# A change to a kernel

A Trainium2 kernel in raw Bass. Each change is traced through the code before it is run; then its result is given, and at the end why.

## The inputs

From the reference program:

~~~python
D_MODEL = 2048
BATCH = 1
SEQ = 512
DEPTH = 2
D_MIX = D_MODEL
N_GROUPS = 4
GROUP_W = D_MIX // N_GROUPS
ROPE_THETA = 500000.0
NORM_EPS = 1e-6
Q_BLOCK = 128
RW_HEAD = 64
RW_HEADS = GROUP_W // RW_HEAD
RW_DECAY_LORA = 32
RW_A_LORA = 32
RW_V_LORA = 32
RW_GN_EPS = 64e-5
RW_COLS = 3 * GROUP_W + RW_DECAY_LORA + RW_A_LORA
ML_HEADS = 4
ML_HEAD = GROUP_W // ML_HEADS
ML_CONV = 4
ML_CHUNK = 64
ML_COLS = 4 * GROUP_W + 2 * ML_HEADS
MLA_HEADS = 4
MLA_V = GROUP_W // MLA_HEADS
MLA_NOPE = 128
MLA_ROPE = 64
MLA_QK = MLA_NOPE + MLA_ROPE
MLA_Q_LORA = 384
MLA_KV_LORA = 256
MLA_COLS = MLA_Q_LORA + MLA_KV_LORA + MLA_ROPE
DA_HEADS = 4
DA_V = GROUP_W // DA_HEADS
DA_QK = DA_V // 2
DA_ROT = DA_QK // 4
DA_COLS = 3 * GROUP_W
IN_WIDTHS = (D_MIX, RW_COLS, ML_COLS, MLA_COLS, DA_COLS)
N_IN = sum(IN_WIDTHS)
kernel_name = 'hybrid_rwkv7_mlstm_mla_diffattn_parallel_heads'
~~~

The reference program's inputs, by name, type and shape:

~~~text
x: float32 [1, 512, 2048]
norm_g: float32 [2, 2048]
w_in: float32 [2, 2048, 7944]
w_out: float32 [2, 2048, 2048]
branch_beta: float32 [2, 4]
rw_mu: float32 [2, 1600]
rw_w0: float32 [2, 512]
rw_w_up: float32 [2, 32, 512]
rw_a0: float32 [2, 512]
rw_a_up: float32 [2, 32, 512]
rw_v0: float32 [1, 512]
rw_v_dn: float32 [1, 512, 32]
rw_v_up: float32 [1, 32, 512]
rw_k_k: float32 [2, 512]
rw_k_a: float32 [2, 512]
rw_r_k: float32 [2, 8, 64]
rw_ln_w: float32 [2, 512]
rw_ln_b: float32 [2, 512]
ml_conv_w: float32 [2, 4, 1024]
ml_conv_b: float32 [2, 1024]
ml_i_b: float32 [2, 4]
ml_f_b: float32 [2, 4]
ml_norm_g: float32 [2, 512]
mla_q_norm_g: float32 [2, 384]
mla_kv_norm_g: float32 [2, 256]
mla_w_q_b: float32 [2, 384, 768]
mla_w_kv_b: float32 [2, 256, 1024]
mla_q_g: float32 [2, 192]
mla_k_g: float32 [2, 192]
da_q_g: float32 [2, 64]
da_k_g: float32 [2, 64]
da_lq1: float32 [2, 64]
da_lk1: float32 [2, 64]
da_lq2: float32 [2, 64]
da_lk2: float32 [2, 64]
da_sub_g: float32 [2, 128]
~~~

## The kernel

This version passes the check below. Parts that the changes do not touch are left out, as marked.

~~~python
from contextlib import ExitStack
import math
import numpy as np
import concourse.bass as bass
from concourse import mybir
F32 = mybir.dt.float32
F32R = mybir.dt.float32r
ALU = mybir.AluOpType
ACT = mybir.ActivationFunctionType
AX = mybir.AxisListType.X
P = 128
D, T, DEPTH = 2048, 512, 2
NT = T // P
KT = D // P
G = 512
EPS = 1e-6
GN_EPS = 64e-5
HEADS = 4
# ... lines 19 to 22 left out
Z0 = 0
RW0 = D
RW_COLS = 3 * G + 64
ML0 = RW0 + RW_COLS
MLA0 = ML0 + 4 * G + 8
DA0 = MLA0 + 704
N_IN = DA0 + 3 * G
# ... lines 30 to 49 stand in the diff
                  ("ml_norm_g", 4), ("mla_q_norm_g", 3), ("mla_kv_norm_g", 2), ("mla_q_g", 2),
# ... lines 51 to 54 left out
CONST = {}
# ... lines 56 to 69 left out
def constants():
# ... lines 71 to 113 left out
    for h in range(HEADS):
# ... lines 115 to 119 left out
    put("sel_u4", s4)
# ... lines 121 to 135 stand in the diff
            return ctx.enter_context(nc.sbuf_tensor(name, shape, dt))
        def sem(name):
            return ctx.enter_context(nc.semaphore(name))
        h_hi = sb("h_hi", [P, KT, T], F32R)
        h_lo = sb("h_lo", [P, KT, T], F32R)
        raw = sb("raw", [P, N_RAW, G])
        w_hi = sb("w_hi", [P, N_SPLIT, G], F32R)
        w_lo = sb("w_lo", [P, N_SPLIT, G], F32R)
# ... lines 144 to 148 left out
        stage = sb("stage", [P, 4, T])
        ARENA = 24832
        arena = sb("arena", [P, ARENA])
        def carve(at, *shape):
            n = int(np.prod(shape))
            assert at + n <= ARENA, (at, n)
            v = arena[:, at:at + n]
            if len(shape) == 2:
                v = v.rearrange("p (a b) -> p a b", a=shape[0])
            if len(shape) == 3:
                v = v.rearrange("p (a b c) -> p a b c", a=shape[0], b=shape[1])
            return v
        class Region:
            def __init__(self, at=0):
                self.at = at
# ... lines 164 to 167 left out
        def const(name, region=None, first=0):
            at, n = CONST[name]
            return (always if region is None else region)[:, at - first:at - first + n]
        ps_proj = ctx.enter_context(nc.psum_tensor("ps_proj", [P, 4, 512], F32))
        ps = ctx.enter_context(nc.psum_tensor("ps", [P, 4, 512], F32))
        p_dram = nc.dram_tensor("projected", (4 * NG, P, T), F32, kind="Internal").ap()
        y_dram = nc.dram_tensor("gated", (KT, P, T), F32, kind="Internal").ap()
# ... lines 175 to 182 stand in the diff
        half_w0, half_a0, half_v0 = small[:, 4:8], small[:, 8:12], small[:, 12:16]
# ... lines 184 to 192 left out
        lam_prod = small[:, 29:31]
# ... lines 194 to 209 stand in the diff
                nc.vector.memset(small[:, 0:60], 0.0).then_inc(s_flags, 1)
                nc.vector.memset(half_flag, 0.0).then_inc(s_flags, 1)
                nc.vector.memset(lam_init, 0.8 - 0.6).then_inc(s_flags, 1)
                nc.vector.memset(one_m_lam_init, 1.0 - (0.8 - 0.6)).then_inc(s_flags, 1)
                nc.vector.memset(rows[:], 0.0).then_inc(s_flags, 1)
                dve.wait_ge(s_flags, 6)
        rg = Region()
# ... lines 217 to 250 left out
        rg = Region()
# ... lines 252 to 256 left out
        la_p = carve(la_p_at, NT, T)
# ... lines 258 to 261 left out
        la_v = rg(NT, G)
# ... lines 263 to 265 left out
        la_pt = rg(NT, T)
# ... lines 267 to 271 left out
        cos_da, sin_da = const("cos_da", at_const, ATT_CONST[0]), const("sin_da", at_const, ATT_CONST[0])
# ... lines 273 to 285 stand in the diff
        ml_acc = rg(2, T)
        ml_sil = rg(2, T)
        ml_v = rg(NT, G)
# ... lines 289 to 309 left out
        s_x_scaled = sem("x_scaled")
# ... lines 311 to 319 stand in the diff
        s_proj_copied = sem("proj_copied")
        s_out_done = sem("out_done")
        s_out_added = sem("out_added")
        s_out_kept = sem("out_kept")
        s_x_prefetched = sem("x_prefetched")
        s_z_loaded = sem("z_loaded")
        s_z_tanh = sem("z_tanh")
        s_y_ready = sem("y_ready")
        s_y_kept = sem("y_kept")
# ... lines 329 to 416 left out
        s_da_sums = sem("da_sums")
        s_da_rs_ready = sem("da_rs_ready")
        s_da_qk_ready = sem("da_qk_ready")
        s_da_half = sem("da_half")
# ... lines 421 to 426 left out
        s_raw_loaded = [sem(f"raw_loaded_{s}") for s in range(N_RAW)]
# ... lines 428 to 431 left out
        def steps_of_weights():
# ... lines 433 to 441 stand in the diff
            raw_count[n % N_RAW] += 16 * len(pieces)
            raw_target.append(raw_count[n % N_RAW])
        with nc.Fori(0, DEPTH) as layer:
            with nc.Block() as block:
                @block.sync
                def _(sp):
# ... lines 448 to 489 left out
                    for n, (source, k, pieces) in enumerate(weight_steps):
                        if n >= N_RAW:
                            sp.wait_ge(s_raw_split, n - N_RAW + 1)
                        at = 0
                        for c0, width in pieces:
                            sp.dma_start(raw[:, n % N_RAW, at:at + width],
                                         a[source][layer, k * P:(k + 1) * P, c0:c0 + width]
                                         ).then_inc(s_raw_loaded[n % N_RAW], 16)
                            at += width
                @block.gpsimd
                def _(pool):
                    for n in range(len(weight_steps)):
                        pool.wait_ge(s_raw_loaded[n % N_RAW], raw_target[n])
                        if n >= N_SPLIT:
# ... lines 504 to 511 stand in the diff
                    mm, turn = nc.tensor.matmul, nc.tensor.transpose
                    progress = Progress()
                    def project(steps):
                        for n in steps:
                            g, k = divmod(n, KT)
                            pe.wait_ge(s_raw_split, n + 1)
                            if g == 0:
                                pe.wait_ge(s_h_split, k + 1)
                            for m in range(4):
                                if k == 0 and g:
                                    pe.wait_ge(s_proj_copied, 4 * (g - 1) + m + 1)
                                w1, w2 = w_hi[:, n % N_SPLIT, :], w_lo[:, n % N_SPLIT, :]
                                part = slice(m * P, (m + 1) * P)
                                h1, h2 = h_hi[:, k, :], h_lo[:, k, :]
                                if g in TOKEN_MAJOR:
                                    products = ((h1[:, part], w1), (h1[:, part], w2), (h2[:, part], w1))
                                else:
                                    products = ((w1[:, part], h1), (w1[:, part], h2), (w2[:, part], h1))
                                for j, (lhsT, rhs) in enumerate(products):
                                    last = mm(ps_proj[:, m, :], lhsT, rhs, start=(k == 0 and j == 0),
                                              stop=(k == KT - 1 and j == 2))
                                if k == KT - 1 and m < 3:
                                    last.then_inc(s_proj_done, 1)
# ... lines 535 to 540 stand in the diff
                    mm(ps[:, 1, 0:2], ones[0:64, :], lam_prod[0:64, :], start=True, stop=True
# ... lines 542 to 544 left out
                    for k in range(KT):
# ... lines 546 to 551 left out
                    pe.wait_ge(s_h_split, KT)
# ... lines 553 to 559 left out
                    for hp in range(4):
                        if hp:
                            pe.wait_ge(s_y_ready, hp)
# ... lines 563 to 638 left out
                        for h in range(2):
                            half = slice(64 * h, 64 * h + 64)
                            for i in range(NT):
                                j = 4 * h + i
                                pt = slice(i * P, (i + 1) * P)
# ... lines 644 to 681 left out
                        fill()
# ... lines 683 to 692 stand in the diff
                        mm(ps[:, 0, :], ones, la_sq[:, j, :], start=(j == 0), stop=(j == 2))
# ... lines 694 to 699 left out
                    for i in range(NT):
                        for j in range(2):
                            last = mm(ps[:, i, :], la_in[:, 3 + j, i * P:(i + 1) * P],
                                      la_wkv[:, j, :].rearrange("p (h c) -> p h c", h=HEADS)[:, :, P:2 * P],
                                      start=(j == 0), stop=(j == 1))
# ... lines 705 to 711 stand in the diff
                        last.then_inc(s_probs_turned, 1)
                        fill()
                        pe.wait_ge(s_probs_t_copied, NT * (n + 1))
                        for j in range(NT):
                            last = mm(ps[:, 0, j * P:T], v[:, j, h * P:(h + 1) * P], pt[:, j, j * P:T],
                                      start=(j == 0), stop=(j == NT - 1))
                        last.then_inc(s_pv_done, 1)
                    for h in range(HEADS):
                        if h:
                            pe.wait_ge(s_y_ready, 4 + h)
# ... lines 722 to 741 left out
                        for i in range(NT):
                            qs, ks = slice(i * P, (i + 1) * P), slice(0, (i + 1) * P)
                            mm(ps[:, i, ks], la_q[:, qs], la_k[:, ks], start=True, stop=False)
                            mm(ps[:, i, ks], la_qp[0:64, qs], la_kp[0:64, ks], start=False, stop=False)
# ... lines 746 to 754 stand in the diff
                        last = mm(ps[:, 3, 4 * i:4 * i + 4], ml_gt[0:36, i * P:(i + 1) * P], sel_u4[0:36, :],
# ... lines 756 to 758 left out
                    for h in range(HEADS):
                        if h:
                            pe.wait_ge(s_y_ready, 8 + h)
# ... lines 762 to 781 left out
# ... lines 782 to 789 stand in the diff
                        pe.wait_ge(s_da_squared, h + 1)
                        mm(ps[:, 0, :], bones, da_sq[:, 0, :], start=True, stop=True)
# ... lines 792 to 800 stand in the diff
                                for m in range(2):
                                    half, b = slice(64 * m, 64 * m + 64), 2 * (i % 2) + m
# ... lines 803 to 833 stand in the diff
# ... lines 834 to 837 left out
                    def evacuate(steps):
                        for g in groups_ended(steps):
                            for m in range(4):
                                if m < 3:
                                    act.wait_ge(s_proj_done, 3 * g + m + 1)
                                else:
                                    act.wait_ge(s_split_used, KT * (g + 1))
                                if g:
                                    act.wait_ge(s_stored[m], 16 * g)
# ... lines 847 to 859 stand in the diff
                        act.dma_start(y_dram[tile], yo).then_inc(s_y_kept, 16)
# ... lines 861 to 868 stand in the diff
                    nc.scalar.activation(lam2, ps[:, 1, 0:2], ACT.Exp).then_inc(s_da_lam_exp, 1)
                    act.wait_ge(s_par_ready, 1)
                    for k in range(KT):
                        act.wait_ge(s_x_turned, k + 1)
                        nc.scalar.activation(h_hi[:, k, :], ps[:, k % 4, :], ACT.Copy, scale=col("norm_g", k)).then_inc(s_h_hi_ready, 1)
                    act.dma_start(rw_const, a["const"][:, RW_CONST[0]:RW_CONST[1]]).then_inc(s_rw_first_loaded, 16)
                    act.dma_start(rw_wup[0:32, :], a["rw_w_up"][layer]).then_inc(s_rw_first_loaded, 16)
# ... lines 876 to 882 stand in the diff
                    act.dma_start(rw_v[:, 2:4, 1:T + 1], p_dram[4 * G_V + 2:4 * G_V + 4].rearrange("j p t -> p j t")).then_inc(s_rw_first_loaded, 16)
                    act.dma_start(rw_in[:, 0, 1:T + 1], p_dram[4 * G_R]).then_inc(s_rw_rk_loaded, 16)
                    act.dma_start(rw_in[:, 1, 1:T + 1], p_dram[4 * G_K]).then_inc(s_rw_rk_loaded, 16)
                    act.wait_ge(s_rw_shifted, 1)
                    nc.scalar.activation(rw_lora[0:32, 1:T + 1], rw_lora[0:32, 1:T + 1], ACT.Tanh).then_inc(s_rw_lora_tanh, 1)
                    for hp in range(4):
# ... lines 889 to 891 left out
                        nc.scalar.activation(rw_t[:, 2, :], ps[:, 2, :], ACT.Tanh, scale=0.5, bias=half_v0[:, hp:hp + 1]).then_inc(s_rw_sig_tanh, 1)
# ... lines 893 to 896 left out
                        nc.scalar.activation(rw_wi, rw_c, ACT.Exp, scale=-1.0).then_inc(s_rw_decay_exp, 1)
# ... lines 898 to 901 left out
                        if hp < 3:
                            act.dma_start(rw_in[:, 0, 1:T + 1], p_dram[4 * G_R + hp + 1]).then_inc(s_rw_rk_loaded, 16)
                            act.dma_start(rw_in[:, 1, 1:T + 1], p_dram[4 * G_K + hp + 1]).then_inc(s_rw_rk_loaded, 16)
# ... lines 905 to 913 left out
                        for h in range(2):
                            nc.scalar.activation(rw_x[:, 4 * h:4 * h + 4, :], ps[:, h, :].rearrange("p (i c) -> p i c", i=NT), ACT.Copy).then_inc(s_rw_x_ready, 1)
                        for h in range(2):
                            nc.scalar.activation(rw_abv[:, :, h, 64:P], ps[:, 2 + h, 0:256].rearrange("p (i c) -> p i c", i=NT), ACT.Copy).then_inc(s_rw_x_ready, 1)
# ... lines 918 to 921 left out
                        for h in range(2):
                            act.wait_ge(s_rw_pu_mm, 2 * hp + h + 1)
                            nc.scalar.activation(rw_pu[:, 4 * h:4 * h + 4, :], ps[:, h, :].rearrange("p (i c) -> p i c", i=NT), ACT.Copy).then_inc(s_rw_pu_ready, 1)
                        fill()
                        act.wait_ge(s_rw_local, hp + 1)
                        for q in range(2):
                            nc.scalar.activation(rw_st[:, 1 + q:NCH + 1:2, :], ps[:, q, :].rearrange("p (i s c) -> p i s c", i=NT, s=2)[:, :, 1, :], ACT.Copy).then_inc(s_rw_h_copied, 1)
# ... lines 929 to 934 left out
# ... lines 935 to 948 stand in the diff
                    act.dma_start(la_pe[0:64, :], p_dram[KPE, 0:64]).then_inc(s_la_loaded, 16)
# ... lines 950 to 952 left out
                    link(nc.scalar.activation(la_rs[:, 0, :], ps[:, 0, :], ACT.Ln, scale=1.0 / 384, bias=EPS))
                    link(nc.scalar.activation(la_rs[:, 1, :], ps[:, 1, :], ACT.Ln, scale=1.0 / 256, bias=EPS))
                    nc.scalar.activation(la_rs, la_rs, ACT.Exp, scale=-0.5).then_inc(s_la_rs_ready, 1)
                    fill()
                    for i in range(NT):
                        act.wait_ge(s_la_v_mm, i + 1)
                        nc.scalar.activation(la_v[:, i, :], ps[:, i, :], ACT.Copy).then_inc(s_la_v_copied, 1)
                    fill()
                    def copy_turned(n, pt):
                        act.wait_ge(s_probs_turned, n + 1)
                        for j in range(NT):
                            nc.scalar.activation(pt[:, j, j * P:T], ps[:, j, j * P:T], ACT.Copy).then_inc(s_probs_t_copied, 1)
                        fill()
                    for h in range(HEADS):
# ... lines 967 to 972 left out
                        nc.scalar.activation(la_k, ps[:, 2, :], ACT.Copy, scale=col("mla_k_g")).then_inc(s_la_heads_copied, 1)
# ... lines 974 to 977 left out
                        nc.scalar.activation(la_rs, la_rs, ACT.Exp, scale=-0.5).then_inc(s_la_heads_rs, 1)
                        fill()
                        act.wait_ge(s_row_max, h + 1)
                        for i in range(NT):
                            nc.scalar.activation(la_p[:, i, 0:(i + 1) * P], ps[:, i, 0:(i + 1) * P], ACT.Exp, scale=192.0 ** -0.5, bias=la_mx[:, i:i + 1], accum_out=la_sum[:, i:i + 1]).then_inc(s_probs_exp, 1)
                        fill(2)
                        copy_turned(h, la_pt)
                        gate(4 + h, 8 + h, la_z, la_e, la_yo)
# ... lines 986 to 993 stand in the diff
                    act.dma_start(ml_v, p_dram[4 * G_MLV:4 * G_MLV + 4].rearrange("j p t -> p j t")).then_inc(s_ml_first_loaded, 16)
                    for h in range(HEADS):
                        act.dma_start(ml_in[:, 0, 3:T + 3], p_dram[4 * G_MLQ + h]).then_inc(s_ml_qk_loaded, 16)
                        act.dma_start(ml_in[:, 1, 3:T + 3], p_dram[4 * G_MLK + h]).then_inc(s_ml_qk_loaded, 16)
                        act.dma_start(ml_o, p_dram[4 * G_MLO + h]).then_inc(s_ml_qk_loaded, 16)
# ... lines 999 to 1003 left out
                        nc.scalar.activation(ml_sil, ml_acc, ACT.Tanh, scale=0.5).then_inc(s_ml_conv_tanh, 1)
                        act.wait_ge(s_ml_qk_loaded, 48 * (h + 1))
                        nc.scalar.activation(ml_oe, ml_o, ACT.Tanh, scale=0.5).then_inc(s_ml_o_tanh, 1)
# ... lines 1007 to 1009 left out
                        for i in range(NT):
                            nc.scalar.activation(ml_w[:, i, i * P:T], ml_w[:, i, i * P:T], ACT.Exp, scale=-1.0).then_inc(s_ml_w_exp, 1)
# ... lines 1012 to 1015 left out
# ... lines 1016 to 1023 stand in the diff
                        act.dma_start(da_in[:, 0, :], p_dram[4 * G_DAQ + h]).then_inc(s_da_loaded, 16)
                        act.dma_start(da_in[:, 1, :], p_dram[4 * G_DAK + h]).then_inc(s_da_loaded, 16)
                        act.wait_ge(s_da_loaded, 32 * (h + 1))
# ... lines 1027 to 1032 stand in the diff
                            act.wait_ge(s_da_row_max, 2 * h + half + 1)
                            for b in range(4):
                                i = 2 * half + b // 2
                                nc.scalar.activation(da_p[:, b, 0:(i + 1) * P], ps[:, b, 0:(i + 1) * P], ACT.Exp, scale=64.0 ** -0.5, bias=da_mx[:, b:b + 1], accum_out=da_sum[:, b:b + 1]).then_inc(s_da_probs_exp, 1)
                        copy_turned(HEADS + h, da_pt)
                        act.wait_ge(s_pv_done, HEADS + h + 1)
# ... lines 1039 to 1056 stand in the diff
                    counts = [0]
# ... lines 1058 to 1062 left out
                    MUL, ADD, SUB, MAX, MIN = ALU.mult, ALU.add, ALU.subtract, ALU.max, ALU.min
                    def gate(n, j, z, e, yo, y):
                        dve.wait_ge(s_z_tanh, n + 1)
                        link(v.scalar_tensor_tensor(out=e, in0=e, scalar=1.0, in1=z, op0=ADD, op1=MUL))
                        if n:
                            dve.wait_ge(s_y_kept, 16 * n)
                        v.scalar_tensor_tensor(out=yo, in0=y, scalar=half_beta[:, j:j + 1], in1=e, op0=MUL, op1=MUL
                                               ).then_inc(s_y_ready, 1)
                        dve.wait_ge(s_y_ready, n + 1)
                    dve.wait_ge(s_params_loaded, 16 * N_PARAM_DMAS)
# ... lines 1073 to 1084 left out
                    v.tensor_tensor(neg_lam, neg_lam, lam_init, SUB).then_inc(s_small_ready, 1)
                    dve.wait_ge(s_x_mean, 1)
                    for i in range(NT):
                        v.tensor_scalar(x_tok[:, i, :], x_tok[:, i, :], rs_x[:, i:i + 1], None, MUL).then_inc(s_x_scaled, 1)
                    for k in range(KT):
                        dve.wait_ge(s_h_hi_ready, k + 1)
                        v.scalar_tensor_tensor(out=h_lo[:, k, :], in0=ps[:, k % 4, :], scalar=col("norm_g", k), in1=h_hi[:, k, :].bitcast(F32), op0=MUL, op1=SUB).then_inc(s_h_split, 1)
# ... lines 1092 to 1258 left out
                    for h in range(HEADS):
# ... lines 1260 to 1278 left out
                        v.scalar_tensor_tensor(out=ml_acc, in0=ml_sil, scalar=1.0, in1=ml_acc, op0=ADD, op1=MUL).then_inc(s_ml_qk_ready, 1)
# ... lines 1280 to 1295 left out
                        dve.wait_ge(s_ml_h_rs, h + 1)
# ... lines 1297 to 1302 stand in the diff
                        wide_sin, wide_cos = (t[:, None, :].to_broadcast([P, 2, T]) for t in (sin_da, cos_da))
                        link(v.tensor_tensor(da_qk, ps[:, 2:4, :], wide_sin, MUL))
                        link(v.tensor_tensor(da_g, da_g, wide_cos, MUL))
# ... lines 1306 to 1312 stand in the diff
                            link(v.reciprocal(da_sum, da_sum))
                            link(v.tensor_scalar(da_sum[:, 1:4:2], da_sum[:, 1:4:2], neg_lam, None, MUL))
                            for i in (2 * f, 2 * f + 1):
                                b, ks = 2 * (i % 2), slice(0, (i + 1) * P)
                                link(v.tensor_scalar(da_a[:, i, ks], da_p[:, b, ks], da_sum[:, b:b + 1], None, MUL))
                                ins = v.scalar_tensor_tensor(out=da_a[:, i, ks], in0=da_p[:, b + 1, ks], scalar=da_sum[:, b + 1:b + 2], in1=da_a[:, i, ks], op0=MUL, op1=ADD)
                                if i % 2:
# ... lines 1320 to 1344 stand in the diff
        "ml_f_b", "ml_norm_g", "mla_q_norm_g", "mla_kv_norm_g", "mla_w_q_b", "mla_w_kv_b", "mla_q_g", "mla_k_g",
        "da_q_g", "da_k_g", "da_lq1", "da_lk1", "da_lq2", "da_lk2", "da_sub_g"]
_OUT = ((1, T, D), "float32")
# ... lines 1348 to 1361 left out
~~~

## The check

Each version is built for the chip and then run in the instruction-level simulator with its race detector on. The run must end, and the outputs must be finite and agree with the reference within bounds. A version can fail by a data race, a semaphore race, a deadlock, NaN or inf, wrong values, a read of memory that it has not written, or a refusal by the build. The simulator fills memory that was never written with NaN and refuses most reads of bytes that still belong to an earlier tile.

## Change 1, to the kernel above

~~~diff
--- before.py
+++ after.py
@@ -30,20 +30,23 @@
 PIECES = (
     [[(RW0 + j * G, G)] for j in range(3)]
     + [[(MLA0 + 512, 256), (RW0 + 3 * G, P), (ML0 + 4 * G, P)]]
-    + [[(Z0 + j * G, G)] for j in range(4)]
-    + [[(MLA0, G)]]
+    + [[(Z0, G)], [(MLA0, G)], [(Z0 + 2 * G, G)]]
     + [[(ML0 + j * G, G)] for j in range(4)]
+    + [[(Z0 + G, G)]]
     + [[(DA0 + j * G, G)] for j in range(3)]
+    + [[(Z0 + 3 * G, G)]]
 )
-(G_R, G_K, G_V, G_MISC, G_Z, G_LAT, G_MLQ, G_MLK, G_MLV, G_MLO, G_DAQ, G_DAK, G_DAV) = (
-    0, 1, 2, 3, 4, 8, 9, 10, 11, 12, 13, 14, 15)
+(G_R, G_K, G_V, G_MISC, G_Z_RW, G_LAT, G_Z_LA, G_MLQ, G_MLK, G_MLV, G_MLO, G_Z_ML, G_DAQ, G_DAK, G_DAV, G_Z_DA) = range(16)
 NG = len(PIECES)
 TOKEN_MAJOR = (G_MLV, G_DAV)
 KV1, KPE, LORA, GATES = (4 * G_MISC + j for j in range(4))
 STEPS = NG * KT
-OUT_STEPS = 4 * KT
+EARLY_K, LATE_K = 12, 4
+EARLY, LATE = 4 * EARLY_K, 4 * LATE_K
+HI_FIRST, HI_LAST = 4 * KT, STEPS + EARLY + 4
 N_RAW, N_SPLIT = 6, 4
 N_PARAM_DMAS = 32
+FILL = dict(da_sums=3, da_scores=2, da_half=3, da_osq=1, da_gate=1)
 ROWS, _at = {}, 0
 for _name, _n in (("rw_mu", 13), ("rw_w0", 4), ("rw_a0", 4), ("rw_v0", 4), ("rw_k_k", 4), ("rw_k_a", 4),
                   ("rw_r_k", 4), ("rw_ln_w", 4), ("rw_ln_b", 4), ("ml_conv_w", 32), ("ml_conv_b", 8),
@@ -121,15 +124,21 @@
     put("pass", np.ones((P, T)))
     return c
 class Progress:
-    def __init__(self):
-        self.done = 0
+    def __init__(self, first=0, end=STEPS):
+        self.done, self.end = first, end
     def ahead(self, n):
-        first, self.done = self.done, min(STEPS, self.done + n)
+        first, self.done = self.done, min(self.end, self.done + n)
         return range(first, self.done)
+    def rest(self):
+        return self.ahead(self.end - self.done)
     def through(self, group):
         return self.ahead(max(0, (group + 1) * KT - self.done))
 def groups_ended(steps):
     return [n // KT for n in steps if n % KT == KT - 1]
+def early_ended(steps):
+    return [(n - STEPS) // EARLY_K for n in steps if (n - STEPS) % EARLY_K == EARLY_K - 1]
+def z_tile(tile):
+    return 4 * (G_Z_RW, G_Z_ML, G_Z_LA, G_Z_DA)[tile // 4] + tile % 4
 def build(nc, a, out):
     with ExitStack() as ctx:
         def sb(name, shape, dt=F32):
@@ -175,8 +184,7 @@
         x_dram = out[0].rearrange("(i p) d -> p i d", p=P)
         ident, ones, bones = const("ident"), const("ones"), const("bones")
         eps_col, gn_eps_col = const("eps")[:, 0:1], const("eps")[:, 1:2]
-        x_tok = carve(0, NT, D)
-        y_all = carve(NT * D, KT, T)
+        x_tok = carve(ARENA - NT * D, NT, D)
         def col(name, j=0):
             return par[:, ROWS[name] + j:ROWS[name] + j + 1]
         beta = small[:, 0:4]
@@ -194,16 +202,15 @@
         half_flag = small[:, 60:61]
         lam_init = small[:, 61:62]
         one_m_lam_init = small[:, 62:63]
-        s_setup, s_setup_x, s_setup_out, s_flags = sem("setup_loaded"), sem("x_loaded"), sem("x_kept"), sem("flags_set")
+        s_setup, s_setup_out, s_flags = sem("setup_loaded"), sem("x_kept"), sem("flags_set")
+        s_setup_x = [sem(f"x_loaded_{i}") for i in range(NT)]
         with nc.Block() as block:
             @block.sync
             def _(sp):
-                sp.dma_start(x_tok, a["x"][0].rearrange("(i p) d -> p i d", p=P)).then_inc(s_setup_x, 16)
                 sp.dma_start(always[:], a["const"][:, 0:ALWAYS]).then_inc(s_setup, 16)
-                sp.wait_ge(s_setup_x, 16)
-                sp.dma_start(x_dram, x_tok).then_inc(s_setup_out, 16)
-                sp.wait_ge(s_setup_out, 16)
-                sp.wait_ge(s_setup, 16)
+                for i in range(NT):
+                    sp.dma_start(x_tok[:, i, :], a["x"][0, i * P:(i + 1) * P, :]).then_inc(s_setup_x[i], 16)
+                sp.dma_start(out[0], a["x"][0]).then_inc(s_setup_out, 16)
             @block.vector
             def _(dve):
                 nc.vector.memset(v_first[:], 0.0).then_inc(s_flags, 1)
@@ -273,13 +280,16 @@
         rg = Region(ATT_CONST[1] - ATT_CONST[0])
         da_in = rg(2, T)
         da_v = rg(NT, G)
-        da_sq, da_g, da_qk, da_rs = rg(2, T), rg(2, T), rg(2, T), rg(2, T)
+        da_sq, da_g, da_rs = rg(2, T), rg(2, T), rg(2, T)
+        da_p_at = rg.at
         da_p = rg(4, T)
+        da_qk = carve(da_p_at, 2, T)
         da_a = rg(NT, T)
         da_pt = rg(NT, T)
-        da_o, da_osq, da_ors = rg(T), rg(T), rg(T)
+        da_o, da_osq, da_ors = da_in[:, 0, :], da_sq[:, 0, :], da_sq[:, 1, :]
         da_z, da_yo, da_e = rg(T), rg(T), rg(T)
         da_mx, da_sum = rg(4), rg(4)
+        assert rg.at <= ARENA - NT * D, rg.at
         rg = Region()
         ml_const = rg(ML_CONST[1] - ML_CONST[0])
         ml_in = rg(2, T + 3)
@@ -311,9 +321,10 @@
         s_x_turned = sem("x_turned")
         s_h_split = sem("h_split")
         s_hi_split = sem("hi_split")
+        s_hi_by_act = sem("hi_by_act")
         s_y_hi_ready = sem("y_hi_ready")
         s_y_split = sem("y_split")
-        s_y_loaded = sem("y_loaded")
+        s_y_loaded = [sem(f"y_loaded_{m}") for m in range(4)]
         s_raw_split = sem("raw_split")
         s_split_used = sem("split_used")
         s_proj_done = sem("proj_done")
@@ -433,9 +444,10 @@
             for g, pieces in enumerate(PIECES):
                 for k in range(KT):
                     yield "w_in", k, pieces
-            for n in range(4):
-                for k in range(KT):
-                    yield "w_out", k, [(n * G, G)]
+            for part in (range(EARLY_K), range(EARLY_K, KT)):
+                for n in range(4):
+                    for k in part:
+                        yield "w_out", k, [(n * G, G)]
         weight_steps = list(steps_of_weights())
         raw_count, raw_target = [0] * N_RAW, []
         for n, (_, _, pieces) in enumerate(weight_steps):
@@ -504,8 +516,11 @@
                             pool.wait_ge(s_split_used, n - N_SPLIT + 1)
                         src = raw[:, n % N_RAW, :]
                         hi, lo = w_hi[:, n % N_SPLIT, :], w_lo[:, n % N_SPLIT, :]
-                        nc.gpsimd.tensor_scalar(hi, src, 1.0, None, ALU.mult).then_inc(s_hi_split, 1)
-                        pool.wait_ge(s_hi_split, n + 1)
+                        if HI_FIRST <= n < HI_LAST:
+                            nc.gpsimd.tensor_scalar(hi, src, 1.0, None, ALU.mult).then_inc(s_hi_split, 1)
+                            pool.wait_ge(s_hi_split, n - HI_FIRST + 1)
+                        else:
+                            pool.wait_ge(s_hi_by_act, n + 1 if n < HI_FIRST else n + 1 - (HI_LAST - HI_FIRST))
                         nc.gpsimd.tensor_tensor(lo, src, hi.bitcast(F32), ALU.subtract).then_inc(s_raw_split, 1)
                 @block.tensor
                 def _(pe):
@@ -535,6 +550,7 @@
                             last.then_inc(s_split_used, 1)
                     def fill(n=1):
                         project(progress.ahead(n))
+                    pe.wait_ge(s_setup, 16)
                     pe.wait_ge(s_params_loaded, 16 * N_PARAM_DMAS)
                     turn(ps[:, 0, 0:P], rows[:, :], ident).then_inc(s_params_turned, 1)
                     pe.wait_ge(s_lam_ready, 1)
@@ -683,10 +699,10 @@
                         pe.wait_ge(s_rw_centred, hp + 1)
                         mm(ps[:, 1, :], bones, rw_sq, start=True, stop=True).then_inc(s_rw_var, 1)
                         if hp == 0:
-                            project(progress.through(G_Z))
+                            project(progress.through(G_Z_RW))
                         else:
                             fill()
-                    project(progress.through(G_LAT))
+                    project(progress.through(G_Z_LA))
                     pe.wait_ge(s_y_ready, 4)
                     pe.wait_ge(s_la_squared, 1)
                     for j in range(3):
@@ -705,7 +721,7 @@
                         last.then_inc(s_la_v_mm, 1)
                     fill()
                     pe.wait_ge(s_la_v_copied, NT)
-                    def turn_probs(n, probs, pt, v, h):
+                    def turn_probs(n, probs, pt, v, h, fill):
                         for j in range(NT):
                             for i in range(j, NT):
                                 last = turn(ps[:, j, i * P:(i + 1) * P], probs[:, i, j * P:(j + 1) * P], ident)
@@ -746,9 +762,9 @@
                             mm(ps[:, i, qs], ident, neg, start=False, stop=True).then_inc(s_scores_mm, 1)
                         fill(2)
                         pe.wait_ge(s_probs_ready, h + 1)
-                        turn_probs(h, la_p, la_pt, la_v, h)
-                        fill()
-                    project(progress.through(G_MLO))
+                        turn_probs(h, la_p, la_pt, la_v, h, fill)
+                        fill()
+                    project(progress.through(G_Z_ML))
                     pe.wait_ge(s_y_ready, 8)
                     pe.wait_ge(s_ml_gates, 1)
                     for i in range(NT):
@@ -782,8 +798,32 @@
                         pe.wait_ge(s_ml_h_sq, h + 1)
                         mm(ps[:, 2, :], ones, ml_sq, start=True, stop=True).then_inc(s_ml_h_sum, 1)
                         fill()
-                    project(progress.through(G_DAV))
+                    project(progress.rest())
                     pe.wait_ge(s_y_ready, 12)
+                    early = Progress(STEPS, STEPS + EARLY)
+                    def out_product(n, k, bank, first, last_k):
+                        pe.wait_ge(s_raw_split, n + 1)
+                        w1, w2 = w_hi[:, n % N_SPLIT, :], w_lo[:, n % N_SPLIT, :]
+                        for i in range(NT):
+                            if first:
+                                yield i
+                            y1, y2 = h_hi[:, k, i * P:(i + 1) * P], h_lo[:, k, i * P:(i + 1) * P]
+                            for j, (lhsT, rhs) in enumerate(((y1, w1), (y1, w2), (y2, w1))):
+                                last = mm(bank[:, i, :], lhsT, rhs, start=(first and j == 0),
+                                          stop=(last_k and j == 2))
+                            if last_k and i < 3:
+                                last.then_inc(s_out_done, 1)
+                        last.then_inc(s_split_used, 1)
+                    def fill_out(n=1):
+                        for s in early.ahead(n):
+                            c, k = divmod(s - STEPS, EARLY_K)
+                            if c == 0:
+                                pe.wait_ge(s_y_split, k + 1)
+                            for i in out_product(s, k, ps_proj, k == 0, k == EARLY_K - 1):
+                                if c:
+                                    pe.wait_ge(s_out_added, 4 * (c - 1) + i + 1)
+                                else:
+                                    pe.wait_ge(s_proj_copied, 4 * NG)
                     for h in range(HEADS):
                         if h:
                             pe.wait_ge(s_y_ready, 12 + h)
@@ -792,9 +832,11 @@
                         mm(ps[:, 1, :], bones, da_sq[:, 1, :], start=True, stop=True)
                         mm(ps[:, 2, :], rot_da, da_g[:, 0, :], start=True, stop=True)
                         mm(ps[:, 3, :], rot_da, da_g[:, 1, :], start=True, stop=True).then_inc(s_da_sums, 1)
+                        fill_out(FILL["da_sums"])
                         pe.wait_ge(s_da_qk_ready, h + 1)
                         for f in range(2):
                             if f:
+                                fill_out(FILL["da_scores"])
                                 pe.wait_ge(s_da_probs_exp, 8 * h + 4)
                             for i in (2 * f, 2 * f + 1):
                                 qs, ks = slice(i * P, (i + 1) * P), slice(0, (i + 1) * P)
@@ -803,31 +845,22 @@
                                     mm(ps[:, b, ks], da_g[half, 0, qs], da_g[half, 1, ks], start=True, stop=False)
                                     last = mm(ps[:, b, qs], ident, neg, start=False, stop=True)
                             last.then_inc(s_da_scores_mm, 1)
+                        fill_out(FILL["da_half"])
                         pe.wait_ge(s_da_half, 2 * h + 2)
-                        turn_probs(HEADS + h, da_a, da_pt, da_v, h)
+                        turn_probs(HEADS + h, da_a, da_pt, da_v, h, fill_out)
+                        fill_out(FILL["da_osq"])
                         pe.wait_ge(s_da_osq_ready, h + 1)
                         mm(ps[:, 1, :], ones, da_osq, start=True, stop=True).then_inc(s_da_osum_mm, 1)
-                    for n in range(STEPS, STEPS + OUT_STEPS):
-                        g, k = divmod(n - STEPS, KT)
-                        bank = (ps, ps_proj)[g % 2]
-                        pe.wait_ge(s_raw_split, n + 1)
-                        if g == 0:
-                            pe.wait_ge(s_y_split, k + 1)
-                        if n == STEPS:
-                            pe.wait_ge(s_y_ready, KT)
-                        if g == 1 and k == 0:
-                            pe.wait_ge(s_proj_copied, 4 * NG)
-                        for i in range(NT):
-                            if g > 1 and k == 0:
-                                pe.wait_ge(s_out_added, 4 * (g - 2) + i + 1)
-                            w1, w2 = w_hi[:, n % N_SPLIT, :], w_lo[:, n % N_SPLIT, :]
-                            y1, y2 = h_hi[:, k, i * P:(i + 1) * P], h_lo[:, k, i * P:(i + 1) * P]
-                            for j, (lhsT, rhs) in enumerate(((y1, w1), (y1, w2), (y2, w1))):
-                                last = mm(bank[:, i, :], lhsT, rhs, start=(k == 0 and j == 0),
-                                          stop=(k == KT - 1 and j == 2))
-                            if k == KT - 1 and i < 3:
-                                last.then_inc(s_out_done, 1)
-                        last.then_inc(s_split_used, 1)
+                        fill_out(FILL["da_gate"] if h < HEADS - 1 else EARLY)
+                    for c in range(4):
+                        bank = (ps, ps_proj)[c % 2]
+                        for k in range(EARLY_K, KT):
+                            s = STEPS + EARLY + c * LATE_K + k - EARLY_K
+                            if c == 0:
+                                pe.wait_ge(s_y_split, k + 1)
+                            for i in out_product(s, k, bank, k == EARLY_K, k == KT - 1):
+                                if c:
+                                    pe.wait_ge(s_out_added, (13 if c == 1 else 4 * c + 9) + i)
                 @block.scalar
                 def _(act):
                     progress, counts = Progress(), [0]
@@ -847,13 +880,19 @@
                                 nc.scalar.activation(stage[:, m, :], ps_proj[:, m, :], ACT.Copy).then_inc(s_proj_copied, 1)
                                 act.wait_ge(s_proj_copied, 4 * g + m + 1)
                                 act.dma_start(p_dram[4 * g + m], stage[:, m, :]).then_inc(s_stored[m], 16)
+                    def high_part(n):
+                        act.wait_ge(s_raw_loaded[n % N_RAW], raw_target[n])
+                        if n >= N_SPLIT:
+                            act.wait_ge(s_split_used, n - N_SPLIT + 1)
+                        nc.scalar.activation(w_hi[:, n % N_SPLIT, :], raw[:, n % N_RAW, :], ACT.Copy
+                                             ).then_inc(s_hi_by_act, 1)
                     def fill(n=1):
                         evacuate(progress.ahead(n))
                     def wait_stored(g):
                         for m in range(4):
                             act.wait_ge(s_stored[m], 16 * (g + 1))
                     def gate(n, tile, z, e, yo):
-                        act.dma_start(z, p_dram[4 * G_Z + tile]).then_inc(s_z_loaded, 16)
+                        act.dma_start(z, p_dram[z_tile(tile)]).then_inc(s_z_loaded, 16)
                         act.wait_ge(s_z_loaded, 16 * (n + 1))
                         nc.scalar.activation(e, z, ACT.Tanh, scale=0.5).then_inc(s_z_tanh, 1)
                         act.wait_ge(s_y_ready, n + 1)
@@ -861,8 +900,9 @@
                     def rstd(dst, src, n, eps):
                         link(nc.scalar.activation(dst, src, ACT.Ln, scale=1.0 / n, bias=eps))
                         return nc.scalar.activation(dst, dst, ACT.Exp, scale=-0.5)
-                    junk = carve(NT * D, D)
+                    junk = carve(0, D)
                     for i in range(NT):
+                        act.wait_ge(s_setup_x[i], 16)
                         link(nc.scalar.activation(junk, x_tok[:, i, :], ACT.Square, accum_out=ms[:, i:i + 1]))
                     rstd(rs_x, ms, D, EPS).then_inc(s_x_mean, 1)
                     act.wait_ge(s_da_lam_mm, 1)
@@ -876,7 +916,11 @@
                     act.dma_start(rw_wup[32:64, :], a["rw_a_up"][layer]).then_inc(s_rw_first_loaded, 16)
                     act.dma_start(rw_vup[0:32, :], a["rw_v_up"][0]).then_inc(s_rw_first_loaded, 16)
                     act.dma_start(rw_vdn, a["rw_v_dn"][0].rearrange("(k p) r -> p k r", p=P)).then_inc(s_rw_first_loaded, 16)
-                    evacuate(progress.through(G_MISC))
+                    for n in range(HI_FIRST + 3):
+                        if n < HI_FIRST:
+                            high_part(n)
+                        if n > KT and n % KT == 2:
+                            evacuate(progress.ahead(KT))
                     wait_stored(G_MISC)
                     act.dma_start(rw_lora[0:64, 1:T + 1], p_dram[LORA, 0:64]).then_inc(s_rw_first_loaded, 16)
                     act.dma_start(rw_v[:, 0:2, 1:T + 1], p_dram[4 * G_V:4 * G_V + 2].rearrange("j p t -> p j t")).then_inc(s_rw_first_loaded, 16)
@@ -935,14 +979,14 @@
                         act.wait_ge(s_rw_var, hp + 1)
                         rstd(rw_nr, ps[:, 1, :], 64, GN_EPS).then_inc(s_rw_rstd, 1)
                         if hp == 0:
-                            evacuate(progress.through(G_Z))
-                            wait_stored(G_Z)
+                            evacuate(progress.through(G_Z_RW))
+                            wait_stored(G_Z_RW)
                         else:
                             fill()
                         gate(hp, hp, rw_z, rw_e, rw_yo)
                     act.wait_ge(s_y_kept, 16 * 4)
-                    evacuate(progress.through(G_LAT))
-                    wait_stored(G_LAT)
+                    evacuate(progress.through(G_Z_LA))
+                    wait_stored(G_Z_LA)
                     act.dma_start(at_const, a["const"][:, ATT_CONST[0]:ATT_CONST[1]]).then_inc(s_la_loaded, 16)
                     act.dma_start(la_in[:, 0:4, :], p_dram[4 * G_LAT:4 * G_LAT + 4].rearrange("j p t -> p j t")).then_inc(s_la_loaded, 16)
                     act.dma_start(la_in[:, 4, :], p_dram[KV1]).then_inc(s_la_loaded, 16)
@@ -986,8 +1030,8 @@
                         fill()
                     act.wait_ge(s_y_kept, 16 * 8)
                     act.dma_start(ml_const, a["const"][:, ML_CONST[0]:ML_CONST[1]]).then_inc(s_ml_first_loaded, 16)
-                    evacuate(progress.through(G_MLO))
-                    wait_stored(G_MLO)
+                    evacuate(progress.through(G_Z_ML))
+                    wait_stored(G_Z_ML)
                     act.wait_ge(s_ml_cleared, 1)
                     act.dma_start(ml_gate[0:4, :], p_dram[GATES, 0:4]).then_inc(s_ml_first_loaded, 16)
                     act.dma_start(ml_gate[32:36, :], p_dram[GATES, 4:8]).then_inc(s_ml_first_loaded, 16)
@@ -1016,8 +1060,10 @@
                         fill()
                         gate(8 + h, 4 + h, ml_z, ml_e, ml_yo)
                     act.wait_ge(s_y_kept, 16 * 12)
-                    evacuate(progress.through(G_DAV))
-                    wait_stored(G_DAV)
+                    evacuate(progress.rest())
+                    wait_stored(NG - 1)
+                    act.wait_ge(s_setup_out, 16)
+                    act.dma_start(x_tok, x_dram).then_inc(s_x_prefetched, 16)
                     act.dma_start(at_const, a["const"][:, ATT_CONST[0]:ATT_CONST[1]]).then_inc(s_da_first_loaded, 16)
                     act.dma_start(da_v, p_dram[4 * G_DAV:4 * G_DAV + 4].rearrange("j p t -> p j t")).then_inc(s_da_first_loaded, 16)
                     for h in range(HEADS):
@@ -1027,6 +1073,17 @@
                         link(nc.scalar.activation(da_sq, da_in, ACT.Square))
                         link(nc.scalar.activation(da_g[:, 0, :], da_in[:, 0, :], ACT.Copy, scale=col("da_q_g")))
                         nc.scalar.activation(da_g[:, 1, :], da_in[:, 1, :], ACT.Copy, scale=col("da_k_g")).then_inc(s_da_squared, 1)
+                        if h == 0:
+                            act.wait_ge(s_split_used, STEPS)
+                            for k in range(EARLY_K + 4):
+                                if k >= 4:
+                                    act.wait_ge(s_y_loaded[k % 4], 16 * (k // 4))
+                                    nc.scalar.activation(h_hi[:, k - 4, :], stage[:, k % 4, :], ACT.Copy
+                                                         ).then_inc(s_y_hi_ready, 1)
+                                if k < EARLY_K:
+                                    if k >= 4:
+                                        act.wait_ge(s_y_split, k - 3)
+                                    act.dma_start(stage[:, k % 4, :], y_dram[k]).then_inc(s_y_loaded[k % 4], 16)
                         act.wait_ge(s_da_sums, h + 1)
                         rstd(da_rs, ps[:, 0:2, :], 64, EPS).then_inc(s_da_rs_ready, 1)
                         for half in range(2):
@@ -1039,18 +1096,17 @@
                         nc.scalar.activation(da_osq, ps[:, 0, :], ACT.Square).then_inc(s_da_osq_ready, 1)
                         act.wait_ge(s_da_osum_mm, h + 1)
                         rstd(da_ors, ps[:, 1, :], P, EPS).then_inc(s_da_ors_ready, 1)
-                        gate(12 + h, 12 + h, da_z, da_e, da_yo)
-                    act.wait_ge(s_y_kept, 16 * KT)
-                    for j in range(4):
-                        act.dma_start(y_all[:, 4 * j:4 * j + 4, :], y_dram[4 * j:4 * j + 4].rearrange("j p t -> p j t")).then_inc(s_y_loaded, 16)
-                    act.dma_start(x_tok, x_dram).then_inc(s_x_prefetched, 16)
-                    act.wait_ge(s_y_loaded, 64)
-                    act.wait_ge(s_split_used, STEPS)
-                    for k in range(KT):
-                        nc.scalar.activation(h_hi[:, k, :], y_all[:, k, :], ACT.Copy).then_inc(s_y_hi_ready, 1)
-                    for g in range(4):
-                        act.wait_ge(s_out_added, 4 * (g + 1))
-                        act.dma_start(x_dram[:, :, g * G:(g + 1) * G], x_tok[:, :, g * G:(g + 1) * G]).then_inc(s_out_kept, 16)
+                        act.dma_start(da_z, p_dram[z_tile(12 + h)]).then_inc(s_z_loaded, 16)
+                        act.wait_ge(s_z_loaded, 16 * (12 + h + 1))
+                        nc.scalar.activation(da_e, da_z, ACT.Tanh, scale=0.5).then_inc(s_z_tanh, 1)
+                        act.wait_ge(s_y_ready, 12 + h + 1)
+                        nc.scalar.activation(h_hi[:, EARLY_K + h, :], da_yo, ACT.Copy).then_inc(s_y_hi_ready, 1)
+                    for n in range(HI_LAST, STEPS + EARLY + LATE):
+                        high_part(n)
+                    for c in range(4):
+                        act.wait_ge(s_out_added, 16 + 4 * (c + 1))
+                        act.dma_start(x_dram[:, :, c * G:(c + 1) * G], x_tok[:, :, c * G:(c + 1) * G]
+                                      ).then_inc(s_out_kept, 16)
                     act.wait_ge(s_out_kept, 64)
                 @block.vector
                 def _(dve):
@@ -1297,6 +1353,26 @@
                         link(v.scalar_tensor_tensor(out=ml_h, in0=ml_h, scalar=half_ml_g[:, h:h + 1], in1=ml_rs, op0=MUL, op1=MUL))
                         link(v.scalar_tensor_tensor(out=ml_h, in0=ml_oe, scalar=1.0, in1=ml_h, op0=ADD, op1=MUL))
                         gate(8 + h, 1, ml_z, ml_e, ml_yo, ml_h)
+                    def split_y(k, y):
+                        dve.wait_ge(s_y_hi_ready, k + 1)
+                        v.tensor_tensor(h_lo[:, k, :], y, h_hi[:, k, :].bitcast(F32), SUB).then_inc(s_y_split, 1)
+                    def add_out(c, bank, steps):
+                        for i in range(NT):
+                            if i < 3:
+                                dve.wait_ge(s_out_done, 3 * taken[0] + i + 1)
+                            else:
+                                dve.wait_ge(s_split_used, steps)
+                            part = x_tok[:, i, c * G:(c + 1) * G]
+                            v.tensor_tensor(part, part, bank[:, i, :], ADD).then_inc(s_out_added, 1)
+                        taken[0] += 1
+                    def fill_out(n=1):
+                        for c in early_ended(early.ahead(n)):
+                            if c == 0:
+                                dve.wait_ge(s_x_prefetched, 16)
+                            add_out(c, ps_proj, STEPS + EARLY_K * (c + 1))
+                    for k in range(EARLY_K):
+                        split_y(k, stage[:, k % 4, :])
+                    early, taken = Progress(STEPS, STEPS + EARLY), [0]
                     dve.wait_ge(s_da_first_loaded, 32)
                     for h in range(HEADS):
                         dve.wait_ge(s_da_sums, h + 1)
@@ -1306,7 +1382,10 @@
                         link(v.tensor_tensor(da_g, da_g, da_qk, ADD))
                         dve.wait_ge(s_da_rs_ready, h + 1)
                         v.tensor_tensor(da_g, da_g, da_rs, MUL).then_inc(s_da_qk_ready, 1)
+                        fill_out(FILL["da_sums"])
                         for f in range(2):
+                            if f:
+                                fill_out(FILL["da_scores"])
                             dve.wait_ge(s_da_scores_mm, 2 * h + f + 1)
                             row_maxima(da_mx, [(b, 2 * f + b // 2) for b in range(4)], 64.0 ** -0.5).then_inc(s_da_row_max, 1)
                             dve.wait_ge(s_da_probs_exp, 8 * h + 4 * f + 4)
@@ -1320,25 +1399,19 @@
                                     ins.then_inc(s_da_half, 1)
                                 else:
                                     link(ins)
+                        fill_out(FILL["da_half"])
+                        fill_out()
                         dve.wait_ge(s_da_ors_ready, h + 1)
                         link(v.scalar_tensor_tensor(out=da_o, in0=ps[:, 0, :], scalar=sub_gain, in1=da_ors, op0=MUL, op1=MUL))
                         gate(12 + h, 3, da_z, da_e, da_yo, da_o)
+                        split_y(EARLY_K + h, da_yo)
+                        fill_out(FILL["da_osq"])
+                        fill_out(FILL["da_gate"] if h < HEADS - 1 else EARLY)
                     link(v.memset(half_flag, 0.5))
                     link(v.memset(lam_init, 0.8 - 0.6 * math.exp(-0.3)))
                     link(v.memset(one_m_lam_init, 1.0 - (0.8 - 0.6 * math.exp(-0.3))))
-                    for k in range(KT):
-                        dve.wait_ge(s_y_hi_ready, k + 1)
-                        v.tensor_tensor(h_lo[:, k, :], y_all[:, k, :], h_hi[:, k, :].bitcast(F32), SUB).then_inc(s_y_split, 1)
-                    dve.wait_ge(s_x_prefetched, 16)
-                    for g in range(4):
-                        bank = (ps, ps_proj)[g % 2]
-                        for i in range(NT):
-                            if i < 3:
-                                dve.wait_ge(s_out_done, 3 * g + i + 1)
-                            else:
-                                dve.wait_ge(s_split_used, STEPS + KT * (g + 1))
-                            part = x_tok[:, i, g * G:(g + 1) * G]
-                            v.tensor_tensor(part, part, bank[:, i, :], ADD).then_inc(s_out_added, 1)
+                    for c in range(4):
+                        add_out(c, (ps, ps_proj)[c % 2], STEPS + EARLY + LATE_K * (c + 1))
             nc.all_engine_barrier(sems_to_clear=of_layer)
 _INS = ["x", "norm_g", "w_in", "w_out", "branch_beta", "rw_mu", "rw_w0", "rw_w_up", "rw_a0", "rw_a_up", "rw_v0",
         "rw_v_dn", "rw_v_up", "rw_k_k", "rw_k_a", "rw_r_k", "rw_ln_w", "rw_ln_b", "ml_conv_w", "ml_conv_b", "ml_i_b",
~~~

### Trace

1. Diff inventory.
 - Constants: new `PIECES` order, five z/lat names, `EARLY`/`LATE` 48/16, `HI_FIRST`=64, `HI_LAST`=308, `FILL`.
 - `Progress(first, end)`, `early_ended`, `z_tile`.
 - `x_tok` moves to the arena's end; `y_all` goes.
 - Setup: per-tile `s_setup_x`, DRAM-to-DRAM copy into `out[0]`, several waits removed.
 - DA region: `da_qk` aliases `da_p`; `da_o`, `da_osq`, `da_ors` alias `da_in`/`da_sq`.
 - Semaphores `s_hi_by_act`, `s_y_loaded[4]`.
 - `w_out` steps reordered: k 0..11 for four columns, then k 12..15.
 - Pool/ACT share the high-part split.
 - PE: `s_setup` wait, group renames, `fill_out` into `ps_proj`, late loop into `ps`/`ps_proj`; the old output loop removed.
 - ACT: `high_part`, x prefetch before DA, y tiles through `stage`, last four y tiles direct.
 - DVE: `split_y`, `add_out`, mirrored `fill_out`.

2. Group order. The list is RW 0-2, misc 3, Z0 4, LAT 5, Z+2G 6, ML 7-10, Z+G 11, DA 12-14, Z+3G 15: 16 entries matching `range(16)`. `z_tile(4)` gives 4*11, holding Z+G; `z_tile(8)` gives 24, Z+2G; `z_tile(12)` gives 60. ML gates use tiles 4..7 after `wait_stored(G_Z_ML)`, LA gates 8..11 after `wait_stored(G_Z_LA)`. Names and bytes agree.

3. Setup. Can ACT read x before it lands? `act.wait_ge(s_setup_x[i], 16)` precedes each Square. The first use of `ident` on PE is behind `pe.wait_ge(s_setup, 16)`. The out copy is waited for by `act.wait_ge(s_setup_out, 16)` before x is read back. `junk` at 0..2047 does not meet `x_tok` at 16640..24831. Later RW writes over either come after the normalization chain.

4. High part. ACT runs n=0..63 and evacuates at n=18, 34, 50, 66. Does it block itself? `high_part(20)` needs `s_split_used` 17, so PE step 16, which needs group 0 copied; that happened at n=18. Evacuation at 18 needs `s_split_used` 16, so step 15, whose high part is already issued. At 66 the last is group 3. Pool at n=64 needs its own `s_hi_split` 1; at n=307, 244; at n=308, `s_hi_by_act` 65, which is ACT's 65th. SP cannot overwrite `raw` before Pool's subtract, which follows the high part. The counts close.

5. DA space. Besides the constants: 1024+2048+3072+2048+2048+2048+1536+8 = 13832 floats, limit 16640, leaving 2808 for `ATT_CONST`. Its lines are left out, and an assertion covers it; no fault can be shown. The x prefetch follows `s_y_kept` 192, hence the last ML reader.

6. DA aliases. `da_qk` is read by a linked add before `s_da_qk_ready`; ACT writes `da_p` only after scores and maxima. `da_osq` overwrites `da_sq` after PE's sums, known through `s_da_sums`. `da_o` is consumed before `s_y_ready`, which ACT awaits before loading the next `da_in`. These aliases are ordered.

7. y through `stage`. `wait_stored(NG - 1)` frees stage, and `s_split_used` 256 frees `h_hi`. At k=4 ACT waits `s_y_loaded[0]` 16, copies tile 0, waits `s_y_split` 1, then reloads slot 0; k=11 is similar, and k=12..15 only copy. `y_dram` tiles 0..11 are all kept at 192. DVE reaches `split_y` before its DA waits, so there is no cycle.

8. Early products. Per head PE does 3+2+3+1+1+1 = 11 steps; three heads give 33. In head 3, `da_sums` reaches 36, ending c=2; DVE adds it in its own `da_sums` fill. Step 36 (absolute 292) waits `s_out_added` 9..12 and gets it. After `da_osq` the count is 43; `fill_out(EARLY)` runs the remaining 43..47, all c=3 and k=7..11, so none yields for a bank wait. The `ps_proj` side is ordered.

9. Late products. c=1 waits 13+i, the early c=3 adds; c=2 waits 17+i; c=3 waits 21+i. What does c=0 wait for before it takes `ps`? Step 304, k=12: `pe.wait_ge(s_y_split, k + 1)` is 13. `s_y_split` is 12 after the early tiles and 13 after head 0's `split_y(EARLY_K + h, da_yo)`. Thus this wait is satisfied three heads earlier. Then `if c:` is false, so no bank wait follows. The removed loop had `pe.wait_ge(s_y_ready, KT)` at its first step.

10. Who still reads `ps` in head 3? After PE's `mm(ps[:, 1, :], ones, da_osq, ...)` with `s_da_osum_mm` 4, ACT reads `ps[:, 1, :]` in `rstd(da_ors, ...)`, then DVE reads `ps[:, 0, :]` in the `da_o` instruction after `s_da_ors_ready` 4. PE's next instructions are steps 299..303 and then step 304, writing `ps[:, 0, :]` with start at i=0 and `ps[:, 1, :]` at i=1.

11. Could another chain order them? Steps 299..303 and 304 wait `s_raw_split`; Pool's part for 304 waits its raw load and `s_split_used` 301. SP waits on Pool's splits. HI_LAST=308 means Pool makes steps 304..307 itself, so ACT's `high_part`, placed after head 3, is not on this path. The final `s_y_split` 16 is awaited only at k=15, step 307, after those writes. DVE's add of early c=3 is awaited only from c=1. No path leads from either head-3 read to step 304. Five intervening steps of twelve matmuls give time, not order. The Trainium skill's PSUM page says two engines on one bank and quadrant at once collide and should be semaphore-guarded by bank.

12. Weighing. Space, split counts, aliases and the early banks close on printed waits. The unguarded PE writes to `ps` banks 0 and 1 against DVE's `da_o` read and ACT's `rstd` read remain unordered in every schedule, though values may come out right if the reads are quick. A race detector working from waits should report this in layer 0. The forecast is a data race.

Verdict before the run: it fails with a data race (chance of passing: 12 in 100).

### Result

The version deadlocked.

~~~text
DeadlockException: Deadlock detected!
simulate(): machine quiescent with 9 timeline(s) still parked — deadlock:
  Core 0: ACT waits for DVE, DVE waits for ACT.
  The program has branches, so an instruction said to be still to come may never run.
  Core 0: ACT is stuck at I-11006 (Activation, kernel.py:1103): y_ready (Sem136) is 13 and must be >= 14. DVE I-11413 (TensorScalarPtr, kernel.py:1125) adds 1 on each pass of its loop, and DVE is stuck in that loop at I-12637; 15 more instructions would add to it.
  Core 0: DVE is stuck at I-12637 (TensorScalarPtr, kernel.py:1125): y_kept (Sem137) is 192 and must be >= 208. ACT I-10258 (DMACopy, kernel.py:899) adds 16 on each pass of its loop, and ACT is stuck in that loop at I-11006; 11 more instructions would add to it.
  Core 0: SP is stuck at I-13201 (FusedRegOps, just before kernel.py:507): raw_split (Sem126) is 282 and must be >= 283. PL I-2262 (TensorTensor, kernel.py:524) adds 1 on each pass of its loop, and PL is stuck in that loop at I-3604; 319 more instructions would add to it.
  Core 0: PL is stuck at I-3604 (TensorScalarPtr, kernel.py:520): split_used (Sem127) is 278 and must be >= 279. PE I-3878 (Matmult, kernel.py:546) adds 1 on each pass of its loop, and PE is stuck in that loop at I-9203; 319 more instructions would add to it.
  Core 0: PE is stuck at I-9203 (EventSema
~~~

## Trying a fix

ACT is stuck waiting for `s_y_ready` 14, DVE for `s_y_kept` 208. Twelve earlier tiles make 192. The change replaced ACT's `gate` call in the DA heads with code that issues no `y_dram` DMA, but DVE's `gate` still asks 16 * 13 in head 1. DVE therefore cannot raise `s_y_ready` to 14. SP (283), Pool (279) and PE, whose entry is cut, are likely stalled behind this cycle. The wait guarded reuse of `da_yo`, now read by ACT's copy and by `split_y`. `s_y_split` equals n once tile n - 1 is split, and `split_y` waits for ACT's copy first, so waiting for n covers both readers. The patch also mends the separate lost wait of trace steps 9 to 11, with `s_y_ready` at `KT` before late column 0.

~~~diff
--- before.py
+++ after.py
@@ -862,4 +862,6 @@
                                 if c:
                                     pe.wait_ge(s_out_added, (13 if c == 1 else 4 * c + 9) + i)
+                                else:
+                                    pe.wait_ge(s_y_ready, KT)
                 @block.scalar
                 def _(act):
@@ -1121,5 +1123,7 @@
                         dve.wait_ge(s_z_tanh, n + 1)
                         link(v.scalar_tensor_tensor(out=e, in0=e, scalar=1.0, in1=z, op0=ADD, op1=MUL))
-                        if n:
+                        if n > EARLY_K:
+                            dve.wait_ge(s_y_split, n)
+                        elif n:
                             dve.wait_ge(s_y_kept, 16 * n)
                         v.scalar_tensor_tensor(out=yo, in0=y, scalar=half_beta[:, j:j + 1], in1=e, op0=MUL, op1=MUL
~~~

Head 1 now waits for `s_y_split` 13, already raised by head 0, and heads 2 and 3 for 14 and 15. Before step 304, `s_y_ready` 16 puts both last readers of `ps` ahead of PE; DVE reaches it after adding only early columns 0 to 2, so no cycle appears. The late counts and the final twelve ACT splits close on paper. The remaining risk is a hidden fault in the unexecuted tail, layer 1 or the left-out semaphore clearing. Chance of passing: 82 in 100.

The patched version passed the check.

The run confirms that the hang is gone and that both layers end with agreeing outputs; the patched version was not run on a chip. The patch cures the stale wait. The `s_y_ready` hunk was not tested alone, so the run does not prove that the check needs it. It holds late column 0's first write until head 3's gating is done, which comes after the last read of `ps` there. The check asked for no other mend.

## Why change 1 failed

The rule comes from the code: a wait whose count is not yet reached needs enough increments that can still run. Before the change, ACT's `gate` served the DA heads too, and its store of `yo` supplied both the count and the protection of the buffer.

A chip would hang too, since no DMA that can still be issued raises the semaphore; the one left, in ACT's `gate`, would next run only in the following layer.

For `ps`, the rule is that a write into a bank must be ordered after the last earlier reads of that bank in the quadrants it writes. The removed `pe.wait_ge(s_y_ready, KT)` did that.

The trace in hindsight. No step visited the `s_y_kept` wait in DVE's `gate`. Step 1 recorded "last four y tiles direct", and step 8 ran heads 0 to 3 through the fills, assuming that `gate(12 + h, 3, ...)` returns each time. DVE stopped in head 1, so the head-3 add that step 8 says step 36 gets never came. Setting the remaining stores against that helper's wait, head by head, would have shown the hang. Step 7 closed "there is no cycle" for the first twelve tiles only.

Steps 9 to 11 found a real second gap: at c=0, `s_y_split` 13 does not protect head 3's reads of `ps`. The patched version closes it with `pe.wait_ge(s_y_ready, KT)` in the late loop. DVE's last `s_y_ready` increment comes after its read of `ps` for `da_o`, which itself waits for `s_da_ors_ready`. Whether the detector would report that race was not shown, because the hang in head 1 comes first. Step 12 therefore ranked a head-3 fault without testing that head 3 is reached, and its forecast of a data race was wrong.

To carry over. When a change drops a DMA or other instruction that increments a semaphore, find every remaining wait on that semaphore, shared helpers included, and check that each target is reached by increments that do not themselves wait behind it. Where the wait also guarded a buffer, its replacement must cover the readers that the buffer has now.
